# A change to a kernel

A Trainium2 kernel in Tile for eight cores. Each change is traced through the code before it is run; then its result is given, and at the end why.

## The inputs

From the reference program:

~~~python
D_MODEL = 1024
BATCH = 1
SEQ = 512
DEPTH = 1
CHUNK = 64
EPS = 1e-6
D_MIX = D_MODEL
ATT_HEADS = 8
ATT_KV_HEADS = 2
ATT_HEAD_DIM = 64
ATT_REP = ATT_HEADS // ATT_KV_HEADS
WINDOW = 128
WIN_CHUNKS = WINDOW // CHUNK
ATT_WIDTH = ATT_HEADS * ATT_HEAD_DIM
KV_WIDTH = ATT_KV_HEADS * ATT_HEAD_DIM
SGU_WIDTH = D_MIX - ATT_WIDTH
SGU_GROUPS = 4
SGU_GROUP_DIM = SGU_WIDTH // SGU_GROUPS
SGU_LEN = 128
IN_WIDTH = ATT_WIDTH + 2 * KV_WIDTH + 2 * SGU_WIDTH
PEER_HEADS = 8
N_KEYS = 128
N_EXPERTS = N_KEYS * N_KEYS
PEER_TOPK = 16
D_KEY = 256
D_HALF = D_KEY // 2
PEER_TOKEN_BLOCK = 128
kernel_name = "hybrid_swa_sink_gmlp_peer_block"
_drawn_inputs = setup_float32
def setup_float32(seed: int = 0) -> dict:
    key = jax.random.key(0)
    ks = jax.random.split(key, 20)
    D = D_MODEL
    nrm = lambda k, shape, s: jax.random.normal(k, shape, jnp.float32) * s
    gain = lambda k: 1.0 + nrm(k, (DEPTH, D), 0.05)
    return {
        "x": nrm(ks[0], (BATCH, SEQ, D), 1.0),
        "c": nrm(ks[1], (BATCH, D), 1.0),
        "w_ada": nrm(ks[2], (DEPTH, D, 6 * D), 0.5 * D ** -0.5),
        "b_ada": nrm(ks[3], (DEPTH, 6 * D), 0.01),
        "g_pre_mix": gain(ks[4]),
        "g_post_mix": gain(ks[5]),
        "g_pre_ffn": gain(ks[6]),
        "g_post_ffn": gain(ks[7]),
        "w_in": nrm(ks[8], (DEPTH, D, IN_WIDTH), D ** -0.5),
        "attn_sinks": nrm(ks[9], (DEPTH, ATT_HEADS), 1.0),
        "sgu_norm": 1.0 + nrm(ks[10], (DEPTH, SGU_WIDTH), 0.05),
        "sgu_w": nrm(ks[11], (DEPTH, SGU_GROUPS, SGU_LEN, SGU_LEN), SGU_LEN ** -0.5),
        "sgu_b": 1.0 + nrm(ks[12], (DEPTH, SGU_GROUPS, SGU_LEN), 0.1),
        "w_out": nrm(ks[13], (DEPTH, D_MIX, D), D_MIX ** -0.5),
        "peer_query": nrm(ks[14], (DEPTH, D, PEER_HEADS * D_KEY), D ** -0.5),
        "peer_keys": nrm(ks[15], (DEPTH, PEER_HEADS, 2, N_KEYS, D_HALF), D_HALF ** -0.5),
        "peer_down": nrm(ks[16], (DEPTH, N_EXPERTS, D), D ** -0.5),
        "peer_up": nrm(ks[17], (DEPTH, N_EXPERTS, D), D ** -0.5),
    }
def setup_float32(seed=0):
    import zlib
    import numpy as np
    out = dict(_drawn_inputs(seed))
    spreads = {}
    factors = {'g_post_ffn': 4.136, 'attn_sinks': 4.288}
    for name, (base, spread) in spreads.items():
        noise = np.random.default_rng([zlib.crc32(name.encode()), seed]).standard_normal(out[name].shape)
        drawn = base * np.exp(spread * noise) if base else spread * noise
        out[name] = __import__('jax').numpy.asarray(drawn.astype(out[name].dtype))
    for name, factor in factors.items():
        out[name] = (out[name] * factor).astype(out[name].dtype)
    return out
def setup_inputs():
    return {k: jnp.asarray(v).astype(jnp.bfloat16) for k, v in setup_float32(0).items()}
~~~

## The kernel

This version passes the check below. Parts that the changes do not touch are left out, as marked.

~~~python
import numpy as np
import ml_dtypes
from contextlib import ExitStack
import concourse.bass as bass
import concourse.tile as tile
from concourse import mybir
F32 = mybir.dt.float32
BF = mybir.dt.bfloat16
F16 = mybir.dt.float16
I32 = mybir.dt.int32
ACT = mybir.ActivationFunctionType
ALU = mybir.AluOpType
AX = mybir.AxisListType
ET = mybir.EngineType
CORES = ("core_a", "core_b", "hbm")
GROUPS = [list(range(8))]
EPS = 1e-6
MAGIC = 8388608.0
NLE = "natural_log_exp_and_others"
def input_shard_spec():
    return {
        "sgu_w": (None, None, "hbm", None),
        "sgu_b": (None, None, "hbm"),
        "peer_query": (None, None, CORES),
        "peer_keys": (None, CORES, None, None, None),
        "peer_down": (None, CORES, None),
        "peer_up": (None, CORES, None),
    }
def kernel(tc, ins, outs):
# ... lines 30 to 42 left out
    blk_d = nc.inline_tensor(blk_np, name="blk_c")
    sy, sc, gp, ve, te = nc.sync, nc.scalar, nc.gpsimd, nc.vector, nc.tensor
    pid = gp.partition_id()
    spid = sy.partition_id()
    with ExitStack() as stack:
        cst = stack.enter_context(tc.tile_pool(name="cst", bufs=1))
        psum = stack.enter_context(tc.tile_pool(name="psum", bufs=8, space=bass.MemoryType.PSUM))
        stack.enter_context(tc.manual_schedule(engines={ET.PE, ET.DVE, ET.Activation, ET.Pool, ET.SP}))
        def ps(name, dt=F32):
            return psum.tile([128, 512 if dt == F32 else 1024], dt, tag="ps", name=name)
        def T(pool, name, shape, dt, **kw):
            return pool.tile(shape, dt, name=name, **kw)
        downT = T(cst, "downT", [128, 8, 2048], BF)
        wq = T(cst, "wq", [128, 8, 256], BF)
        keysT = T(cst, "keysT", [128, 2, 128], BF)
        HK = (3, 5)
        hall = [T(cst, f"hall{hf}", [128, 8, HK[hf], 64], BF) for hf in range(2)]
        lall = T(cst, "lall", [128, 8, 8, 64], BF)
        ident = T(cst, "ident", [128, 128], F32)
        identb = T(cst, "identb", [128, 128], BF)
        ident16 = T(cst, "ident16", [128, 128], F16)
        iotab = T(cst, "iotab", [128, 128], BF)
        iotai = T(cst, "iotai", [128, 128], I32)
        selb = T(cst, "selb", [128, 4, 64], BF)
# ... lines 67 to 71 left out
        modall = T(cst, "modall", [128, 48], F32)
        modc = T(cst, "modc", [128, 48], F32)
        pc = T(cst, "pc", [128, 84], F32)
        scr = T(cst, "scr", [1, 8], F32)
        scrb = T(cst, "scrb", [1, 8], BF)
        gg2 = T(cst, "gg2", [128, 8], F32)
        x1T = T(cst, "x1T", [128, 8, 64], F32)
        h2h = [T(cst, f"h2h{hf}", [128, HK[hf], 64], BF) for hf in range(2)]
        h2l = T(cst, "h2l", [128, 8, 64], BF)
        x1f = T(cst, "x1f", [128, 3, 128], F32)
        ggf = T(cst, "ggf", [128, 128], F32)
        ggl = T(cst, "ggl", [64, 256], F32)
        fs = ExitStack()
        fr = fs.enter_context(tc.tile_pool(name="front", bufs=1))
# ... lines 86 to 88 left out
        ADA = ((0, 3), (24, 2), (40, 1))
        w_ada = [T(cst if e == 2 else fr, f"w_ada{e}", [128, 8, n * 128], BF) for e, (_, n) in enumerate(ADA)]
        wi_sv = T(fr, "wi_sv", [128, 8, 512], BF)
        wi_su = T(fr, "wi_su", [128, 8, 512], BF)
# ... lines 93 to 99 left out
        wo = ins["w_out"][0]
        def load_ada(e):
            c0, n = ADA[e]
            for k0 in (0, 4):
                sy.dma_start(out=w_ada[e][:, k0:k0 + 4, :],
                             in_=wa[:, k0:k0 + 4, bass.ds(spid * (n * 128) + c0 * 128, n * 128)])
        def load_wi(w, k0, k1, c0, c1):
            sy.dma_start(out=w[:, k0:k1, :], in_=wi[:, k0:k1, c0:c1])
        load_wi(wi_sv, 0, 4, 1280, 1792)
        wsn = T(fr, "wsn", [64, 4, 128], BF)
        wsr = T(fr, "wsr", [64, 4, 128], BF)
        sgw = ins["sgu_w"][0].rearrange("g i j -> i g j")
        sy.dma_start(out=wsr[:], in_=sgw)
        load_ada(0)
        load_wi(wi_sv, 4, 8, 1280, 1792)
        sy.dma_start(out=flags[:], in_=flags_d[bass.ds(spid, 1), :, :].rearrange("o p f -> (o p) f"))
        gains = ("g_pre_mix", "g_post_mix", "g_pre_ffn", "g_post_ffn")
        for i in (0, 1):
            sy.dma_start(out=prow[i * 8:i * 8 + 8, :], in_=col(ins[gains[i]][0]))
        load_wi(wi_qkv, 0, 3, 0, 768)
        dns = []
        def load_down(*parts):
            for i in parts:
                if i % 2 == 0:
                    dns.append(T(cst, f"dn{i // 2}", [128, 2, 1024], BF, tag="dn", bufs=5))
                sy.dma_start(out=dns[i // 2][:, i % 2, :], in_=ins["peer_down"][0, i * 128:i * 128 + 128, :])
        sc.dma_start(out=crow[:], in_=col(ins["c"][0]))
        sc.dma_start(out=prow[36:84, :], in_=col(ins["b_ada"][0]))
        sc.dma_start(out=prow[32:36, :], in_=col(ins["sgu_norm"][0]))
        for i in (2, 3):
            sc.dma_start(out=prow[i * 8:i * 8 + 8, :], in_=col(ins[gains[i]][0]))
        gp.dma_start(out=xt[64:128, :], in_=ins["x"][0, bass.ds(pid * 64, 64), :])
        gp.dma_start(out=xt[0:64, :], in_=ins["x"][0, bass.ds(((pid + 7) % 8) * 64, 64), :])
        gp.iota(iotai[:], [[1, 128]], base=0, channel_multiplier=0)
        iotap = T(fr, "iotap", [128, 1], I32)
        gp.iota(iotap[:], [[1, 1]], base=0, channel_multiplier=1)
        bB = T(fr, "bB", [128, 4, 64], F32)
        brow = T(fr, "brow", [1, 4, 64], BF)
        gp.dma_start(out=brow[:], in_=ins["sgu_b"][0:1])
# ... lines 139 to 151 left out
        sc.preload_act_table_set(NLE)
        def warm(n):
            pj = ps("pj")
            for _ in range(n):
                te.matmul(pj[:], onesb[:], junk[:], start=True, stop=True)
# ... lines 157 to 176 left out
        ve.tensor_copy(iotab[:], iotai[:])
        def mod_local(e):
            n = ADA[e][1]
            pm = ps("pm")
            pm3 = pm[:, 0:2 * n].rearrange("p (j e) -> p j e", e=2)
            for j in range(n):
                for k in range(8):
                    te.matmul(pm3[:, j, :], w_ada[e][:, k, j * 128:j * 128 + 128], cb[:, k, :],
                              start=(k == 0), stop=(k == 7))
            return pm3
        def mod_send(e, pm3):
            c0, n = ADA[e]
            ve.tensor_reduce(modl[e][:], pm3[:], AX.X, ALU.add)
            if e < 2:
                sy.dma_start(out=scr[:, e:e + 1], in_=modl[e][0:1, 0:1])
            dst = modall[:, c0:c0 + 8 * n].rearrange("p (r j) -> p r j", r=8)
            with tc.collective(replica_groups=GROUPS, shared_outs=[dst], sems=1, stream=f"mod{e}") as cc:
                inc = cc.remote_dma_broadcast_einops(dst, modl[e][:], remote_sem=cc.sems[0],
                                                     repeat="R p f -> S p R f")
                cc.wait_inc(cc.sems[0], inc, acquire=[dst])
        def mod_add(e):
            c0, n = ADA[e]
            s = slice(c0, c0 + 8 * n)
            ve.tensor_tensor(modc[:, s], modall[:, s], pc[:, 36 + c0:36 + c0 + 8 * n], ALU.add)
        ssx = T(fr, "ssx", [128, 4], F32)
        sqj = T(fr, "sqj", [128, 1024], BF)
        sc.activation(sqj[:], xt[:], ACT.Square, accum_out=ssx[:, 0:1])
        sc.activation(ssx[:, 1:2], ssx[:, 0:1], ACT.Ln, scale=1.0 / 1024, bias=epsT[:])
        sc.activation(ssx[:, 2:3], ssx[:, 1:2], ACT.Exp, scale=-0.5)
        pxT = ps("pxT", BF)
        pxT3 = pxT[:].rearrange("p (k t) -> p k t", k=8)
        for k in range(8):
            te.transpose(pxT3[:, k, :], xt[:, k * 128:k * 128 + 128], identb[:])
        pm0 = mod_local(0)
        dg = T(fr, "dg", [128, 128], F32)
        ve.tensor_scalar(dg[:], ident[:], ssx[:, 2:3], None, ALU.mult)
        mod_send(0, pm0)
        load_wi(wi_qkv, 3, 6, 0, 768)
        load_wi(wi_qkv, 6, 8, 0, 768)
        sy.dma_start(out=wi_su[:], in_=wi[:, :, 768:1280])
        load_ada(1)
        for n0, n1 in ((0, 512), (512, 768), (768, 1024)):
            sy.dma_start(out=w_out[:, 4:8, n0:n1], in_=wo[512:1024, n0:n1].rearrange("(g p) n -> p g n", p=128))
            for b in range(2):
                sy.dma_start(out=w_out[64 * b:64 * b + 64, 0:4, n0:n1],
                             in_=wo[256 * b:256 * b + 256, n0:n1].rearrange("(i c) n -> c i n", c=64))
        prs = ps("prs")
        te.matmul(prs[:, 0:128], onesf[:], dg[:], start=True, stop=True)
        pp2 = ps("pp2", BF)
        te.transpose(pp2[:, 0:84], prow[:], identb[0:84, 0:84])
        sc.copy(pc[:], pp2[:, 0:84])
        rsB = T(fr, "rsB", [128, 128], F32)
        ve.tensor_copy(rsB[:], prs[:, 0:128])
        xnT = T(fr, "xnT", [128, 8, 128], F32)
        ve.tensor_tensor(xnT[:], pxT3[:], rsB[:].unsqueeze(1).broadcast_to([128, 8, 128]), ALU.mult)
        sc.preload_act_table(ACT.Gelu)
        warm(6)
        mod_add(0)
        gs1 = T(fr, "gs1", [128, 8], F32)
        ve.scalar_tensor_tensor(gs1[:], modc[:, 8:16], 1.0, pc[:, 0:8], ALU.add, ALU.mult)
# ... lines 237 to 240 left out
        for k in range(8):
            if k in (2, 5, 7):
                sc.activation(h1[:, k, :], xnT[:, k, :], ACT.Identity, bias=modc[:, k:k + 1], scale=gs1[:, k:k + 1])
            else:
                ve.tensor_scalar(h1[:, k, :], xnT[:, k, :], gs1[:, k:k + 1], modc[:, k:k + 1], ALU.mult, ALU.add)
        xT = T(fr, "xT", [128, 8, 64], F32)
        sc.copy(xT[:], pxT3[:, :, 64:128])
# ... lines 248 to 251 left out
        ve.scalar_tensor_tensor(wsn[:, :, 64:128], wsr[:, :, 0:64], flags[0:64, 2:3], wsn[:, :, 64:128],
                                ALU.mult, ALU.add)
        ve.tensor_scalar(mrow[:, :, 0:64], mrow[:, :, 64:128], flags[0:1, 1:2], None, ALU.add)
        sink = T(fr, "sink", [128, 4], F32)
        ve.tensor_copy(sink[:], sinkb[:])
        nsink = T(fr, "nsink", [128, 4], F32)
        ve.tensor_scalar(nsink[:], sinkb[:], -1.0, None, ALU.mult)
        def proj_tok(dst, w):
            for k in range(8):
                te.matmul(dst, h1[:, k, :], w(k), start=(k == 0), stop=(k == 7))
        def proj_col(dst, w, t0):
            for k in range(8):
                te.matmul(dst, w(k), h1[:, k, t0:128], start=(k == 0), stop=(k == 7))
        state = {"i": 0}
        pds = {}
        def dtrans(n):
            for _ in range(n):
                i1 = state["i"]
                if i1 >= 16:
                    return
                state["i"] += 1
                pd = pds[i1] = ps("pd", BF)
                for k in range(8):
                    te.transpose(pd[:, k * 128:k * 128 + 128], dns[i1 // 2][:, i1 % 2, k * 128:k * 128 + 128],
                                 identb[:])
        def dcopy(i1, eng):
            dst = downT[:, :, i1 * 128:i1 * 128 + 128]
            src = pds.pop(i1)[:].rearrange("p (k e) -> p k e", k=8)
            if eng is sc:
                sc.copy(dst, src)
            else:
                ve.tensor_copy(dst, src)
        psv = ps("psv")
        proj_tok(psv[:], lambda k: wi_sv[:, k, :])
# ... lines 286 to 296 left out
        KS = ((0, 6), (6, 8))
# ... lines 298 to 354 left out
        mixed = T(fr, "mixed", [128, 4, 64], F32)
        for g in range(4):
            ve.scalar_tensor_tensor(mixed[:, g, :], pmx[:, g * 64:g * 64 + 64], pc[:, 32 + g:33 + g],
                                    bB[:, g, :], ALU.mult, ALU.add)
        mod_send(1, pm1)
        ch = ExitStack()
        cch = ch.enter_context(tc.collective(replica_groups=GROUPS, sems=3, stream="h2",
                                             shared_outs=[hall[0][:], hall[1][:], lall[:]]))
        load_down(*range(9))
        s3 = T(fr, "s3", [128, 64], F32)
        ve.tensor_copy(s3[:], px3[:, 0:64])
        ve.tensor_tensor(am[:, 6, :], am[:, 3, :], am[:, 5, :], ALU.add)
        ve.reciprocal(am[:, 7, :], am[:, 6, :])
        pn = T(fr, "pn", [128, 4, 128], F16)
        for i in range(4):
            ve.tensor_scalar(pn[:, i, :], pe[:, i, :], am[:, 7, i:i + 1], None, ALU.mult)
        uT = T(fr, "uT", [128, 4, 64], F32)
        sc.activation(uT[:], psu3[:], ACT.Gelu)
# ... lines 373 to 378 left out
        PT = T(fr, "PT", [128, 2, 4, 64], F16)
# ... lines 380 to 386 left out
        warm(1)
        ve.tensor_copy(cat[:, 0:4, :], pO[:, 0:256].rearrange("p (i q) -> p i q", i=4))
        bc8 = lambda ap: ap.unsqueeze(2).broadcast_to([128, ap.shape[1], 64])
        bct = lambda ap, n: ap.unsqueeze(1).broadcast_to([128, n, 64])
        H = (slice(0, HK[0]), slice(HK[0], 8))
        rst = T(fr, "rst", [128, 6, 64], F32)
        comb = T(fr, "comb", [128, 8, 3, 64], BF)
        mixg = T(fr, "mixg", [128, 8, 64], F32)
        mg2 = T(fr, "mg2", [128, 8, 64], F32)
        xg2 = T(fr, "xg2", [128, 8, 64], F32)
        tmp = T(fr, "tmp", [128, 8, 64], F32)
        tmp2 = T(fr, "tmp2", [128, 8, 64], F32)
        h2 = T(fr, "h2", [128, 8, 64], F32)
        gxT = T(fr, "gxT", [128, 8, 64], F32)
        gp.tensor_tensor(gxT[:], xT[:], bc8(gg1[:]), ALU.mult)
        pss1 = ps("pss1")
        for n0, n1 in ((0, 4), (4, 6), (6, 8)):
            pmix = ps("pmix")
            for n in range(n0, n1):
# ... lines 406 to 410 left out
            ve.tensor_tensor(mixg[:, h], pmix3[:], bc8(gg1[:, h]), ALU.mult)
            ve.tensor_tensor(comb[:, h, 2, :], pmix3[:], gxT[:, h], ALU.mult)
            sc.activation(comb[:, h, 1, :], mixg[:, h], ACT.Square)
            sc.activation(comb[:, h, 0, :], pmix3[:], ACT.Square)
        for k in range(8):
            te.matmul(pss1[:, 0:192], onesb[:], comb[:, k].rearrange("p v t -> p (v t)"), start=(k == 0), stop=(k == 7))
# ... lines 417 to 425 left out
        sc.activation(r1, r1, ACT.Exp, scale=-0.5)
# ... lines 427 to 434 left out
        sc.activation(r2, r2, ACT.Exp, scale=-0.5)
        for i1 in range(1, 9):
            dcopy(i1, sc)
        def gather(dst, src, i):
            inc = cch.remote_dma_broadcast_einops(
                dst[:].rearrange("p r k t -> p r (k t)"), src.rearrange("p k t -> p (k t)"),
                remote_sem=cch.sems[i], repeat="R p f -> S p R f")
            cch.wait_inc(cch.sems[i], inc, acquire=[dst[:]])
        for hf in range(2):
            h = H[hf]
            ve.tensor_tensor(tmp[:, h], mg2[:, h], bct(r1, HK[hf]), ALU.mult)
            ve.tensor_tensor(tmp[:, h], tmp[:, h], xg2[:, h], ALU.add)
            ve.tensor_tensor(tmp2[:, h], tmp[:, h], bct(r2, HK[hf]), ALU.mult)
            ve.tensor_tensor(h2h[hf][:], tmp2[:, h], bc8(sh2[:, h]), ALU.add)
            gather(hall[hf], h2h[hf][:], hf)
            if hf == 0:
                sy.dma_start(out=scrb[:, 2:3], in_=h2h[0][0:1, 0, 0:1])
                load_down(9)
        sy.dma_start(out=scrb[:, 0:1], in_=h2h[1][0:1, 0, 0:1])
        sy.dma_start(out=keysn[:], in_=ins["peer_keys"][0, 0].rearrange("q n d -> n q d"))
        sy.dma_start(out=wq[:], in_=ins["peer_query"][0].rearrange("(k p) n -> p k n", p=128))
        for hf in range(2):
            ve.tensor_tensor(h2[:, H[hf]], tmp2[:, H[hf]], bc8(sh2[:, H[hf]]), ALU.add)
            ve.tensor_tensor(h2l[:, H[hf]], h2[:, H[hf]], h2h[hf][:], ALU.subtract)
        gather(lall, h2l[:], 2)
        ch.close()
        sy.dma_start(out=scrb[:, 1:2], in_=lall[0:1, 0, 0, 0:1])
        load_ada(2)
        load_down(*range(10, 16))
        for hf in range(2):
            h = H[hf]
            ve.tensor_tensor(tmp[:, h], mixg[:, h], bct(r1, HK[hf]), ALU.mult)
            ve.tensor_tensor(x1T[:, h], tmp[:, h], xT[:, h], ALU.add)
        x1p = T(cst, "x1p", [128, 4, 16, 8], F32)
        ve.tensor_copy(x1p[:].rearrange("p m j c -> p c m j"), x1T[:].rearrange("p c (m j) -> p c m j", m=4))
        fs.close()
        bk = stack.enter_context(tc.tile_pool(name="back", bufs=1))
        up = T(bk, "up", [128, 16, 1024], BF)
        ga = T(bk, "ga", [128, 16, 512], BF)
        for hh in range(4):
            sy.dma_start(out=up[:, hh * 4:hh * 4 + 4, :],
                         in_=ins["peer_up"][0, hh * 512:hh * 512 + 512, :].rearrange("(a p) d -> p a d", p=128))
        sy.dma_start(out=selb[:], in_=sel_d[:, :].rearrange("p (c q) -> p c q", c=4))
        sy.dma_start(out=blk[:], in_=blk_d[:, :])
        def a_part(pa, i1, hf):
            for k in range(HK[hf]):
                te.matmul(pa[:].rearrange("p (r t) -> p r t", r=8),
                          downT[:, hf * HK[0] + k, i1 * 128:i1 * 128 + 128], hall[hf][:, :, k, :],
                          start=(hf == 0 and k == 0), stop=(hf == 1 and k == HK[1] - 1))
        pas = []
        def a_tile(i1):
            pa = pas[i1] if i1 < len(pas) else ps("pa")
            if i1 >= len(pas):
                a_part(pa, i1, 0)
            a_part(pa, i1, 1)
            sc.activation(ga[:, i1, :], pa[:], ACT.Gelu)
        sc.preload_act_table(ACT.Gelu)
        pas += [ps("pa") for _ in range(4)]
        for i1 in range(4):
            a_part(pas[i1], i1, 0)
        for i1 in range(3):
            a_part(pas[i1], i1, 1)
            sc.activation(ga[:, i1, :], pas[i1][:], ACT.Gelu)
        pkt = ps("pkt", BF)
        for j in range(2):
            te.transpose(pkt[:, j * 128:j * 128 + 128], keysn[:, j, :], identb[:])
        ve.tensor_copy(keysT[:], pkt[:, 0:256].rearrange("p (a n) -> p a n", a=2))
        def a_next(i1):
            nxt = state["i"]
            dtrans(1)
            a_tile(i1)
            if nxt < 16:
                dcopy(nxt, sc)
        qh = T(bk, "qh", [128, 2, 512], BF)
        ql = T(bk, "ql", [128, 2, 512], BF)
        pqs = [ps("pqq") for _ in range(2)]
        for e, hf in ((0, 0), (0, 1), (1, 0), (1, 1)):
            for k in range(8):
                hx = lall[:, :, k, :] if e else (hall[0][:, :, k, :] if k < HK[0] else hall[1][:, :, k - HK[0], :])
                te.matmul(pqs[hf][:].rearrange("p (r t) -> p r t", r=8), wq[:, k, hf * 128:hf * 128 + 128],
                          hx, start=(e == 0 and k == 0), stop=(e == 1 and k == 7))
        for hf in range(2):
            sc.copy(qh[:, hf, :], pqs[hf][:])
            ve.tensor_tensor(ql[:, hf, :], pqs[hf][:], qh[:, hf, :], ALU.subtract)
        sp = T(bk, "sp", [128, 4, 2, 128], F32, tag="act", bufs=2)
        L = T(bk, "L", [128, 2, 4, 2, 16], F32)
        sp2 = T(bk, "sp2", [128, 4, 2, 128], F32, tag="act", bufs=2)
        for hf in range(2):
            if hf:
                a_next(3)
            pss = ps("pss")
            for tt in range(4):
                for e, q in enumerate((qh, ql)):
                    te.matmul(pss[:, tt * 128:tt * 128 + 128], q[:, hf, tt * 128:tt * 128 + 128], keysT[:, hf, :],
                              start=(e == 0), stop=(e == 1))
            ve.scalar_tensor_tensor(sp[:, :, hf, :].bitcast(I32),
# ... lines 531 to 558 left out
        dlt = T(bk, "dlt", [128, 4, 50], F32)
        ve.tensor_tensor(dlt[:], cnd[:, 0], b50(cnd[:, 0, :, 0:1]), ALU.subtract)
        px1 = ps("px1")
        for m in range(3):
            te.transpose(px1[:, m * 128:m * 128 + 128], x1p[:, m].rearrange("p j c -> p (j c)"), ident[:])
        sc.copy(x1f[:], px1[:, 0:384].rearrange("p (m d) -> p m d", m=3))
        a_next(4)
        sc.preload_act_table_set(NLE)
        ex = T(bk, "ex", [128, 4, 50], F32)
        sc.activation(ex[:], dlt[:], ACT.Exp)
        sc.preload_act_table(ACT.Gelu)
        top = T(bk, "top", [128, 4, 16], F32)
        cr = T(bk, "cr", [128, 4, 50], F32)
# ... lines 572 to 583 left out
        Z = T(bk, "Z", [128, 2, 4], F32)
# ... lines 585 to 589 left out
        K = T(bk, "K", [128, 4, 16], F32)
# ... lines 591 to 602 left out
        ve.tensor_tensor(g0[:], K[:], ci[:], ALU.subtract)
        ve.tensor_scalar(cint[:, 0], ci[:], -1.0, None, ALU.add)
        ve.tensor_scalar(g0[:], g0[:], -1.0 / 64, 32.0 / 31, ALU.add, ALU.mult)
        ve.tensor_scalar(cint[:, 1], cint[:, 0], 7, None, ALU.logical_shift_right)
        ve.tensor_scalar(cint[:, 2], cint[:, 0], 127, None, ALU.bitwise_and)
        ve.tensor_tensor(sel3[:, :, 2, :], g0[:], Z[:, 1, :].unsqueeze(2).broadcast_to([128, 4, 16]), ALU.mult)
        ve.tensor_copy(sel3[:, :, 0:2, :].rearrange("p t v j -> p v t j"), cint[:, 1:3])
        a_next(5)
        a_next(6)
        a_next(7)
        a_next(8)
        pT = ps("pT")
        for tt in range(4):
            te.matmul(pT[0:48, tt * 128:tt * 128 + 128], sel3[:, tt].rearrange("p v j -> p (v j)"), identb[:],
                      start=True, stop=True)
        pks = T(bk, "pks", [48, 512], BF)
        ve.tensor_copy(pks[:], pT[0:48, :])
        pkr = T(bk, "pkr", [128, 3, 64], BF)
        with tc.collective(replica_groups=GROUPS, shared_outs=[pkr[:]], sems=1, stream="pk") as cc:
            inc = cc.remote_dma_broadcast_einops(pkr[:], pks[:], remote_sem=cc.sems[0],
                                                 rearrange="R (v j) (S t) -> S (R j) v t", sizes={"j": 16})
            cc.wait_inc(cc.sems[0], inc, acquire=[pkr[:]])
        grecv = []
        iota16 = T(bk, "iota16", [128, 128, 16], BF)
        gp.tensor_copy(iota16[:], iotab[:].unsqueeze(2).broadcast_to([128, 128, 16]))
        ohs = {}
        def hots(m):
            o2 = T(cst, f"o2_{m}", [128, 128, 16], BF, tag="dn", bufs=5)
            o1 = T(cst, f"o1_{m}", [128, 128, 16], BF, tag="dn", bufs=5)
            pick = lambda v: pkr[:, v, m * 16:m * 16 + 16].unsqueeze(1).broadcast_to([128, 128, 16])
            ve.tensor_tensor(o2[:], iota16[:], pick(1), ALU.is_equal)
            ve.tensor_tensor(o1[:], iota16[:], pick(0), ALU.is_equal)
            ve.tensor_tensor(o1[:], o1[:], pick(2), ALU.mult)
            ohs[m] = (o1, o2)
        def gates(m):
            gs = T(bk, f"gs{m}", [128, 128, 16], BF, tag="gs", bufs=2)
            gr = T(bk, f"gr{m}", [128, 8, 16, 16], BF)
            for t4 in range(4):
                pg = ps("pg")
                o1, o2 = ohs[m]
                for tt in range(4):
                    t = t4 * 4 + tt
                    te.matmul(pg[:, tt * 128:tt * 128 + 128], o2[:, :, t], o1[:, :, t], start=True, stop=True)
                sc.copy(gs[:, :, t4 * 4:t4 * 4 + 4].rearrange("p i t -> p t i"),
                        pg[:].rearrange("p (t i) -> p t i", t=4))
            with tc.collective(replica_groups=GROUPS, shared_outs=[gr[:]], sems=1, stream=f"g{m}") as cc:
                inc = cc.remote_dma_broadcast_einops(
                    gr[:].rearrange("p r i t -> p r (i t)"), gs[:].rearrange("p (s i) t -> p s (i t)", s=8),
                    remote_sem=cc.sems[0], rearrange="R p S f -> S p R f")
                cc.wait_inc(cc.sems[0], inc, acquire=[gr[:]])
            grecv.append(gr)
        yrecvs = []
        def acts(m):
            act = T(bk, f"act{m}", [128, 16, 8, 16], BF, tag="act", bufs=2)
            for i0, i2 in ((0, 12), (12, 16)) if m == 0 else ((0, 16),):
                ve.tensor_tensor(
                    act[:, i0:i2], ga[:, i0:i2].rearrange("p i (r t) -> p i r t", r=8)[:, :, :, m * 16:m * 16 + 16],
                    grecv[m][:, :, i0:i2].rearrange("p r i t -> p i r t"), ALU.mult)
            return act
        def y_tile(m, act, n0, n1, ysend, mid, eng=sc):
            py = ps("py")
            for i1 in range(16):
                te.matmul(py[:, 0:n1 - n0], act[:, i1].rearrange("p r t -> p (r t)"), up[:, i1, n0:n1],
                          start=(i1 == 0), stop=(i1 == 15))
                if i1 in mid:
                    mid[i1]()
            if eng is sc:
                sc.copy(ysend[:, n0:n1], py[:, 0:n1 - n0])
            else:
                ve.tensor_copy(ysend[:, n0:n1], py[:, 0:n1 - n0])
        def y_send(m, ysend, n0, n1):
            if m < 3:
                dst, src, pat = yrecvs[m][:], ysend[:], "R (S j) (c n) -> S (j c) R n"
            else:
                dst, src, pat = yrecvs[m][:, n0:n1], ysend[:, n0:n1], "R (S j) n -> S (R j) n"
            if m < 3:
                with tc.collective(replica_groups=GROUPS, shared_outs=[dst], sems=1, stream=f"y{m}") as cc:
                    inc = cc.remote_dma_broadcast_einops(dst, src, remote_sem=cc.sems[0], rearrange=pat, sizes={"c": 8})
                    cc.wait_inc(cc.sems[0], inc, acquire=[dst])
            else:
                cc, sem = lay["cc"], lay["cc"].sems[n0 > 0]
                inc = cc.remote_dma_broadcast_einops(dst, src, remote_sem=sem, rearrange=pat)
                cc.wait_inc(sem, inc, acquire=[dst])
        fsd = {}
        lay = {}
        def late():
            pxl = lay["x"] = ps("pxl")
            pgl = ps("pgl")
            for h in range(2):
                for dst, src in ((pgl, gge[:]), (pxl, x1p[:, 3])):
                    src4 = src.rearrange("p j (c h) -> p h j c", h=2)[:, h]
                    tmpc = T(bk, f"tc{h}{len(lay)}", [128, 64], F32, tag="tc", bufs=4)
                    lay[(h, len(lay))] = tmpc
                    ve.tensor_copy(tmpc[:].rearrange("p (j c) -> p j c", j=16), src4)
                    te.transpose(dst[0:64, h * 128:h * 128 + 128], tmpc[:], ident[:])
            sc.copy(ggl[:], pgl[0:64, 0:256])
        def final_a(m):
            yrecv = yrecvs[m]
            fsm = T(bk, f"fsm{m}", [128, 4], F32)
            if m < 3:
                yo = T(bk, f"yo{m}", [128, 128], F32, tag="yo", bufs=1)[:]
                ve.tensor_reduce(yo, yrecv[:].rearrange("p r n -> p n r"), AX.X, ALU.add)
                np_, gf = 128, ggf
            else:
                yo = ps("po")[0:64, 0:256]
                for c in range(4):
                    te.matmul(yo, selb[:, c, :], yrecv[:, c * 256:c * 256 + 256], start=(c == 0), stop=(c == 3))
                    if c == 2:
                        late()
                np_, gf = 64, ggl
            w = yo.shape[1]
            ysq = T(bk, f"ysq{m}", [np_, w], F32, tag=f"ysq{np_}", bufs=1)
            sc.activation(ysq[:], yo, ACT.Square, accum_out=fsm[0:np_, 0:1])
            fy = T(bk, f"fy{m}", [np_, w], F32, tag=f"fy{np_}", bufs=1)
            ve.tensor_tensor(fy[:], yo, gf[:], ALU.mult)
            fsd[m] = (fsm, fy)
        def final_b(m):
            fsm, fy = fsd[m]
            nb = 8 if m < 3 else 4
            n, w = 16 * nb, 1024 // nb
            pss_ = ps("pss_")
            te.matmul(pss_[0:n, 0:1], blk[0:n, 0:128] if m < 3 else blk[0:64, 128:192], fsm[0:n, 0:1],
                      start=True, stop=True)
            sc.activation(fsm[0:n, 1:2], pss_[0:n, 0:1], ACT.Ln, scale=1.0 / 1024, bias=epsT[0:n, :])
            sc.activation(fsm[0:n, 2:3], fsm[0:n, 1:2], ACT.Exp, scale=-0.5)
            fin = T(bk, f"fin{m}", [n, w], BF, tag=f"fin{n}", bufs=2 if m < 3 else 1)
            ve.scalar_tensor_tensor(fin[:], fy[:], fsm[0:n, 2:3], x1f[:, m, :] if m < 3 else lay["x"][0:64, 0:256],
                                    ALU.mult, ALU.add)
            dst = out[0].rearrange("(r m j) (c d) -> m (j c) r d", m=4, j=16, c=nb)[m]
            if m < 3:
                fall = T(bk, f"fall{m}", [128, 8, 128], BF, tag="fall", bufs=2)
                with tc.collective(replica_groups=GROUPS, shared_outs=[fall[:]], sems=1, stream=f"f{m}") as cc:
                    inc = cc.remote_dma_broadcast_einops(fall[:], fin[:], remote_sem=cc.sems[0],
                                                         repeat="R p n -> S p R n")
                    cc.wait_inc(cc.sems[0], inc, acquire=[fall[:]])
                sy.dma_start(out=dst, in_=fall[:])
            else:
                cc, fall = lay["cc"], lay["fall"]
                for i in range(2):
                    s = slice(32 * i, 32 * i + 32)
                    inc = cc.remote_dma_broadcast_einops(fall[s], fin[s], remote_sem=cc.sems[2 + i],
                                                         repeat="R p n -> S p R n")
                    cc.wait_inc(cc.sems[2 + i], inc, acquire=[fall[s]])
                for i in range(2):
                    s = slice(32 * i, 32 * i + 32)
                    sy.dma_start(out=dst[s], in_=fall[s])
                lay["block"].close()
        hots(0)
        pm2 = mod_local(2)
        a_next(9)
        a_next(10)
        hots(1)
        mod_send(2, pm2)
        a_next(11)
        gates(0)
        hots(2)
        a_next(12)
        a_next(13)
        gates(1)
        hots(3)
        a_next(14)
        gates(2)
        a_next(15)
        act = acts(0)
        sc.preload_act_table_set(NLE)
        nxt = None
        for m in range(4):
            ysend = T(bk, f"ysend{m}", [128, 1024], BF, tag="ysend", bufs=2)
            yrecvs.append(T(bk, f"yrecv{m}", [128, 1024] if m == 3 else [128, 8, 128], BF, tag="yrecv", bufs=2))
            if m < 3:
                nxt = acts(m + 1)
            if m == 0:
                mod_add(2)
                ve.tensor_tensor(gg2[:], modc[:, 40:48], pc[:, 24:32], ALU.mult)
                gge = T(cst, "gge", [128, 16, 8], F32)
                ve.tensor_copy(gge[:], gg2[:].unsqueeze(1).broadcast_to([128, 16, 8]))
            mid = {11: lambda: final_a(m - 1), 15: lambda: final_b(m - 1)} if m else {}
            y_tile(m, act, 0, 512, ysend, mid)
            if m == 0:
                gates(3)
# ... lines 783 to 785 left out
            if m < 3:
                y_tile(m, act, 512, 1024, ysend, {})
                y_send(m, ysend, 0, 1024)
            else:
                lay["fall"] = T(bk, "fall3", [128, 8, 256], BF, tag="gs", bufs=2)
                lay["block"] = ExitStack()
                lay["cc"] = lay["block"].enter_context(tc.collective(
                    replica_groups=GROUPS, sems=4, stream="end",
                    shared_outs=[yrecvs[3][:], lay["fall"][0:64]]))
                y_tile(m, act, 512, 768, ysend, {})
                y_send(m, ysend, 0, 768)
                y_tile(m, act, 768, 896, ysend, {}, ve)
                y_tile(m, act, 896, 1024, ysend, {})
                y_send(m, ysend, 768, 1024)
            act = nxt
        final_a(3)
        final_b(3)
~~~

## The check

Each version is built for the chip and then run in the instruction-level simulator with its race detector on. The run must end, and the outputs must be finite and agree with the reference within bounds. A version can fail by a data race, a semaphore race, a deadlock, NaN or inf, wrong values, a read of memory that it has not written, or a refusal by the build. The simulator fills memory that was never written with NaN and refuses most reads of bytes that still belong to an earlier tile. Tile gives a tile its slot at its first write; tiles of one tag take their slots in the order in which the code first writes them, while other ready work may be reordered; a deadlock over slots is found when the kernel is built. The race detector takes semaphore waits and drains, with what follows from them, as order. Queue order serves between TensorE's matmuls and transposes, except in the row-tile case below; on another engine it does not order a compute instruction's write after an earlier compute instruction's read, whatever the distance. It also counts as data races, when nothing orders them, two engines on one PSUM bank and 32-partition quadrant, reads included; two matmuls from different row tiles of one tiling mode into one bank and quadrant; and two Pool instructions in which different Q7 cores both read or both write the same 16 partitions, the cores being counted from each operand's start partition. A wait on an engine's compute instruction covers its earlier compute instructions. Most reads of SBUF or PSUM bytes last written under another tensor's name are refused, padding included.

## Change 1, to the kernel above

~~~diff
--- before.py
+++ after.py
@@ -57,7 +57,10 @@
         keysT = T(cst, "keysT", [128, 2, 128], BF)
         HK = (3, 5)
         hall = [T(cst, f"hall{hf}", [128, 8, HK[hf], 64], BF) for hf in range(2)]
-        lall = T(cst, "lall", [128, 8, 8, 64], BF)
+        lall = [T(cst, f"lall{e}", [128, 8, 4, 64], BF, tag=f"g{e}", bufs=1) for e in range(2)]
+        hallP = [T(cst, f"hallP{e}", [128, 8, 4, 64], BF, tag=f"g{2 + e}", bufs=1) for e in range(2)]
+        h2 = T(cst, "h2", [128, 8, 64], F32)
+        h2P = T(cst, "h2P", [128, 8, 64], BF)
         ident = T(cst, "ident", [128, 128], F32)
         identb = T(cst, "identb", [128, 128], BF)
         ident16 = T(cst, "ident16", [128, 128], F16)
@@ -75,7 +78,6 @@
         scr = T(cst, "scr", [1, 8], F32)
         scrb = T(cst, "scrb", [1, 8], BF)
         gg2 = T(cst, "gg2", [128, 8], F32)
-        x1T = T(cst, "x1T", [128, 8, 64], F32)
         h2h = [T(cst, f"h2h{hf}", [128, HK[hf], 64], BF) for hf in range(2)]
         h2l = T(cst, "h2l", [128, 8, 64], BF)
         x1f = T(cst, "x1f", [128, 3, 128], F32)
@@ -118,6 +120,13 @@
             sy.dma_start(out=prow[i * 8:i * 8 + 8, :], in_=col(ins[gains[i]][0]))
         load_wi(wi_qkv, 0, 3, 0, 768)
         dns = []
+        def load_blocks(i, n):
+            if i % 2 == 0:
+                dns.append(T(cst, f"dn{i // 2}", [128, 2, 1024], BF, tag="dn", bufs=5))
+            dst = dns[i // 2][:, i % 2:i % 2 + n, :].rearrange("p h (a d) -> p (h a) d", a=4)
+            src = ins["peer_down"][0, i * 128:i * 128 + n * 128, :].rearrange("(b i) d -> i b d", i=32)
+            for q in range(4):
+                sy.dma_start(out=dst[32 * q:32 * q + 32], in_=src[:, :, 256 * q:256 * q + 256])
         def load_down(*parts):
             for i in parts:
                 if i % 2 == 0:
@@ -199,7 +208,7 @@
             s = slice(c0, c0 + 8 * n)
             ve.tensor_tensor(modc[:, s], modall[:, s], pc[:, 36 + c0:36 + c0 + 8 * n], ALU.add)
         ssx = T(fr, "ssx", [128, 4], F32)
-        sqj = T(fr, "sqj", [128, 1024], BF)
+        sqj = T(fr, "sqj", [128, 1024], BF, tag="t2", bufs=1)
         sc.activation(sqj[:], xt[:], ACT.Square, accum_out=ssx[:, 0:1])
         sc.activation(ssx[:, 1:2], ssx[:, 0:1], ACT.Ln, scale=1.0 / 1024, bias=epsT[:])
         sc.activation(ssx[:, 2:3], ssx[:, 1:2], ACT.Exp, scale=-0.5)
@@ -227,7 +236,7 @@
         sc.copy(pc[:], pp2[:, 0:84])
         rsB = T(fr, "rsB", [128, 128], F32)
         ve.tensor_copy(rsB[:], prs[:, 0:128])
-        xnT = T(fr, "xnT", [128, 8, 128], F32)
+        xnT = T(fr, "xnT", [128, 8, 128], F32, tag="t4", bufs=1)
         ve.tensor_tensor(xnT[:], pxT3[:], rsB[:].unsqueeze(1).broadcast_to([128, 8, 128]), ALU.mult)
         sc.preload_act_table(ACT.Gelu)
         warm(6)
@@ -267,13 +276,15 @@
         def dtrans(n):
             for _ in range(n):
                 i1 = state["i"]
-                if i1 >= 16:
-                    return
                 state["i"] += 1
                 pd = pds[i1] = ps("pd", BF)
                 for k in range(8):
                     te.transpose(pd[:, k * 128:k * 128 + 128], dns[i1 // 2][:, i1 % 2, k * 128:k * 128 + 128],
                                  identb[:])
+        def dblocks(*tiles):
+            for i1 in tiles:
+                ve.transpose(downT[:, :, i1 * 128:i1 * 128 + 128].rearrange("p k (a i) -> p a k i", a=4),
+                             dns[i1 // 2][:, i1 % 2, :].rearrange("p (a k j) -> p a k j", a=4, k=8))
         def dcopy(i1, eng):
             dst = downT[:, :, i1 * 128:i1 * 128 + 128]
             src = pds.pop(i1)[:].rearrange("p (k e) -> p k e", k=8)
@@ -358,8 +369,8 @@
                                     bB[:, g, :], ALU.mult, ALU.add)
         mod_send(1, pm1)
         ch = ExitStack()
-        cch = ch.enter_context(tc.collective(replica_groups=GROUPS, sems=3, stream="h2",
-                                             shared_outs=[hall[0][:], hall[1][:], lall[:]]))
+        cch = ch.enter_context(tc.collective(replica_groups=GROUPS, sems=6, stream="h2",
+                                             shared_outs=[t[:] for t in hall + lall + hallP]))
         load_down(*range(9))
         s3 = T(fr, "s3", [128, 64], F32)
         ve.tensor_copy(s3[:], px3[:, 0:64])
@@ -390,13 +401,13 @@
         bct = lambda ap, n: ap.unsqueeze(1).broadcast_to([128, n, 64])
         H = (slice(0, HK[0]), slice(HK[0], 8))
         rst = T(fr, "rst", [128, 6, 64], F32)
-        comb = T(fr, "comb", [128, 8, 3, 64], BF)
+        comb = T(fr, "comb", [128, 8, 3, 64], BF, tag="t4", bufs=1)
         mixg = T(fr, "mixg", [128, 8, 64], F32)
         mg2 = T(fr, "mg2", [128, 8, 64], F32)
         xg2 = T(fr, "xg2", [128, 8, 64], F32)
-        tmp = T(fr, "tmp", [128, 8, 64], F32)
+        tmp = T(fr, "tmp", [128, 8, 64], F32, tag="t2", bufs=1)
         tmp2 = T(fr, "tmp2", [128, 8, 64], F32)
-        h2 = T(fr, "h2", [128, 8, 64], F32)
+        x1T = T(fr, "x1T", [128, 8, 64], F32)
         gxT = T(fr, "gxT", [128, 8, 64], F32)
         gp.tensor_tensor(gxT[:], xT[:], bc8(gg1[:]), ALU.mult)
         pss1 = ps("pss1")
@@ -449,18 +460,25 @@
             gather(hall[hf], h2h[hf][:], hf)
             if hf == 0:
                 sy.dma_start(out=scrb[:, 2:3], in_=h2h[0][0:1, 0, 0:1])
-                load_down(9)
+                load_blocks(9, 1)
         sy.dma_start(out=scrb[:, 0:1], in_=h2h[1][0:1, 0, 0:1])
         sy.dma_start(out=keysn[:], in_=ins["peer_keys"][0, 0].rearrange("q n d -> n q d"))
         sy.dma_start(out=wq[:], in_=ins["peer_query"][0].rearrange("(k p) n -> p k n", p=128))
         for hf in range(2):
             ve.tensor_tensor(h2[:, H[hf]], tmp2[:, H[hf]], bc8(sh2[:, H[hf]]), ALU.add)
             ve.tensor_tensor(h2l[:, H[hf]], h2[:, H[hf]], h2h[hf][:], ALU.subtract)
-        gather(lall, h2l[:], 2)
+        for i in (10, 12, 14):
+            load_blocks(i, 2)
+        for e in range(2):
+            gather(lall[e], h2l[:, 4 * e:4 * e + 4, :], 2 + e)
+        for q in range(4):
+            for a in range(4):
+                gp.tensor_copy(h2P[32 * q:32 * q + 32, a:8:4, :], h2[32 * a:32 * a + 32, 2 * q:2 * q + 2, :])
+        for e in range(2):
+            gather(hallP[e], h2P[:, 4 * e:4 * e + 4, :], 4 + e)
         ch.close()
-        sy.dma_start(out=scrb[:, 1:2], in_=lall[0:1, 0, 0, 0:1])
+        sy.dma_start(out=scrb[:, 1:2], in_=hallP[1][0:1, 0, 0, 0:1])
         load_ada(2)
-        load_down(*range(10, 16))
         for hf in range(2):
             h = H[hf]
             ve.tensor_tensor(tmp[:, h], mixg[:, h], bct(r1, HK[hf]), ALU.mult)
@@ -484,9 +502,14 @@
         pas = []
         def a_tile(i1):
             pa = pas[i1] if i1 < len(pas) else ps("pa")
-            if i1 >= len(pas):
+            if i1 >= len(pas) and i1 < 9:
                 a_part(pa, i1, 0)
-            a_part(pa, i1, 1)
+            if i1 < 9:
+                a_part(pa, i1, 1)
+            else:
+                for k in range(8):
+                    te.matmul(pa[:].rearrange("p (r t) -> p r t", r=8), downT[:, k, i1 * 128:i1 * 128 + 128],
+                              hallP[k // 4][:, :, k % 4, :], start=(k == 0), stop=(k == 7))
             sc.activation(ga[:, i1, :], pa[:], ACT.Gelu)
         sc.preload_act_table(ACT.Gelu)
         pas += [ps("pa") for _ in range(4)]
@@ -495,22 +518,18 @@
         for i1 in range(3):
             a_part(pas[i1], i1, 1)
             sc.activation(ga[:, i1, :], pas[i1][:], ACT.Gelu)
+        dblocks(9, 10, 11)
         pkt = ps("pkt", BF)
         for j in range(2):
             te.transpose(pkt[:, j * 128:j * 128 + 128], keysn[:, j, :], identb[:])
         ve.tensor_copy(keysT[:], pkt[:, 0:256].rearrange("p (a n) -> p a n", a=2))
-        def a_next(i1):
-            nxt = state["i"]
-            dtrans(1)
-            a_tile(i1)
-            if nxt < 16:
-                dcopy(nxt, sc)
+        dblocks(12, 13)
         qh = T(bk, "qh", [128, 2, 512], BF)
         ql = T(bk, "ql", [128, 2, 512], BF)
         pqs = [ps("pqq") for _ in range(2)]
         for e, hf in ((0, 0), (0, 1), (1, 0), (1, 1)):
             for k in range(8):
-                hx = lall[:, :, k, :] if e else (hall[0][:, :, k, :] if k < HK[0] else hall[1][:, :, k - HK[0], :])
+                hx = lall[k // 4][:, :, k % 4, :] if e else (hall[0][:, :, k, :] if k < HK[0] else hall[1][:, :, k - HK[0], :])
                 te.matmul(pqs[hf][:].rearrange("p (r t) -> p r t", r=8), wq[:, k, hf * 128:hf * 128 + 128],
                           hx, start=(e == 0 and k == 0), stop=(e == 1 and k == 7))
         for hf in range(2):
@@ -521,7 +540,7 @@
         sp2 = T(bk, "sp2", [128, 4, 2, 128], F32, tag="act", bufs=2)
         for hf in range(2):
             if hf:
-                a_next(3)
+                a_tile(3)
             pss = ps("pss")
             for tt in range(4):
                 for e, q in enumerate((qh, ql)):
@@ -562,7 +581,7 @@
         for m in range(3):
             te.transpose(px1[:, m * 128:m * 128 + 128], x1p[:, m].rearrange("p j c -> p (j c)"), ident[:])
         sc.copy(x1f[:], px1[:, 0:384].rearrange("p (m d) -> p m d", m=3))
-        a_next(4)
+        a_tile(4)
         sc.preload_act_table_set(NLE)
         ex = T(bk, "ex", [128, 4, 50], F32)
         sc.activation(ex[:], dlt[:], ACT.Exp)
@@ -607,10 +626,8 @@
         ve.tensor_scalar(cint[:, 2], cint[:, 0], 127, None, ALU.bitwise_and)
         ve.tensor_tensor(sel3[:, :, 2, :], g0[:], Z[:, 1, :].unsqueeze(2).broadcast_to([128, 4, 16]), ALU.mult)
         ve.tensor_copy(sel3[:, :, 0:2, :].rearrange("p t v j -> p v t j"), cint[:, 1:3])
-        a_next(5)
-        a_next(6)
-        a_next(7)
-        a_next(8)
+        for i1 in range(5, 11):
+            a_tile(i1)
         pT = ps("pT")
         for tt in range(4):
             te.matmul(pT[0:48, tt * 128:tt * 128 + 128], sel3[:, tt].rearrange("p v j -> p (v j)"), identb[:],
@@ -636,7 +653,7 @@
             ohs[m] = (o1, o2)
         def gates(m):
             gs = T(bk, f"gs{m}", [128, 128, 16], BF, tag="gs", bufs=2)
-            gr = T(bk, f"gr{m}", [128, 8, 16, 16], BF)
+            gr = T(cst, f"gr{m}", [128, 8, 16, 16], BF, tag=f"g{m}", bufs=1)
             for t4 in range(4):
                 pg = ps("pg")
                 o1, o2 = ohs[m]
@@ -747,23 +764,22 @@
                     s = slice(32 * i, 32 * i + 32)
                     sy.dma_start(out=dst[s], in_=fall[s])
                 lay["block"].close()
+        dblocks(14, 15)
         hots(0)
         pm2 = mod_local(2)
-        a_next(9)
-        a_next(10)
+        a_tile(11)
+        a_tile(12)
         hots(1)
         mod_send(2, pm2)
-        a_next(11)
+        a_tile(13)
         gates(0)
         hots(2)
-        a_next(12)
-        a_next(13)
+        a_tile(14)
         gates(1)
+        act = acts(0)
         hots(3)
-        a_next(14)
+        a_tile(15)
         gates(2)
-        a_next(15)
-        act = acts(0)
         sc.preload_act_table_set(NLE)
         nxt = None
         for m in range(4):
~~~

### Trace

**Step 1. The hunks, in order.**
1. `lall` becomes two tiles [128, 8, 4, 64] under tags `g0`, `g1`. `hallP` adds two more under `g2`, `g3`. `h2` moves into `cst` and `h2P` is new.
2. `x1T` leaves `cst`.
3. `load_blocks` is new: it writes `dn` tiles with rows laid out per quadrant.
4. `sqj` takes tag `t2` in `front`.
5. `xnT` takes tag `t4`.
6. `dtrans` loses its guard; `dblocks` (VectorE transposes) is new.
7. The h2 collective has six semaphores and six shared outputs.
8. `comb` shares `t4`, `tmp` shares `t2`, and `x1T` moves into `front`.
9. Tiles 9 to 15 load through `load_blocks`; `lall` is gathered in halves; sixteen Pool copies fill `h2P`, then two more gathers run; the `scrb` read moves to `hallP[1]`.
10. `a_tile` takes `hallP` for tiles 9 and up.
11. `a_next` goes; `dblocks(9, 10, 11)` and `dblocks(12, 13)` arrive; `hx` indexes the halves.
12. `a_next` calls become `a_tile` calls, for 3, 4 and 5 to 10.
13. `gr{m}` moves to `cst` under tag `g{m}`.
14. The tail is reordered: `dblocks(14, 15)`, `a_tile` 11 to 15, and `acts(0)` now sits between `gates(1)` and `hots(3)`.

**Step 2. Does the block layout match `h2P`?** `load_blocks` gives dn[32q+i, h, 256a+d] = down[128·tile+32a+i, 256q+d]. The transpose views the free axis as (a, k, j) with j = 32 and writes `p a k i`. Hence downT[32q+j, k, 32a+i] holds expert 32a+i, feature 256q+32k+j.

The matching activation for chunk k on partition 32q+j is feature 128·(2q + k//4) + 32·(k%4) + j. In `h2` that is partition 32·(k%4)+j, column 2q + k//4. The copy `h2P[32 * q:32 * q + 32, a:8:4, :]` from `h2[32 * a:32 * a + 32, 2 * q:2 * q + 2, :]` puts columns 2q and 2q+1 at k = a and a+4. Checks: q=0, a=0 gives k=0 from column 0 and k=4 from column 1; q=2, a=1 gives k=1 and 5 from columns 4 and 5; q=3, a=3 gives k=3 and 7 from columns 6 and 7. All agree, and the sixteen copies cover all of `h2P`. `hallP[k // 4][:, :, k % 4, :]` then picks the same k.

The Trainium skill's VectorE page says the VectorE transpose works in independent 32×32 blocks into SBUF, which is exactly what this layout needs. Operands are BF16 SBUF tiles over 128 partitions, with dims 4, 8, 32.

**Step 3. Do the Pool copies race on cores?** Both operands of every copy start at a multiple of 32 and span 32 partitions, so cores 0 and 1 take the first and second 16 each time. Two copies reading the same `h2` partitions use the same core for each half; so do two writing the same `h2P` partitions. `h2` comes from VectorE, so no Pool core reads another Pool core's bytes. The full-width Pool instruction on `gxT` touches other bytes, and the copies wait on `h2`, which follows from `comb` and so from `gxT`. No conflict is visible here.

**Step 4. Do the gathers keep their semaphores apart?** `hall` uses 0 and 1, `lall` uses 2 and 3 (`2 + e`), `hallP` uses 4 and 5 (`4 + e`). With `sems=6` each has one increment stream and one wait. All six destinations are in `shared_outs`. The `lall` and `hallP` sources are slices of four adjacent k, so `p k t -> p (k t)` is one run of 256 elements.

**Step 5. `dn` slots, five of 4096 bytes.** dn0 to dn4 hold tiles 0 to 9. Tile 9 goes into the second half of dn4, which `load_down(*range(9))` created at i=8. dn5, dn6 and dn7 then take the slots of dn0, dn1 and dn2, whose transposes serve tiles 0 to 5, copied by `dcopy` up to 8 before these loads. The `dtrans` calls for 0 to 8 lie in left-out lines; `dcopy(i1, sc)` for 1 to 8 shows they happened.

Next in tag order come o2_0 (dn3's slot), o1_0 (dn4's, after `dblocks(9, 10, 11)`), o2_1 (dn5's), o1_1 (dn6's, after `dblocks(12, 13)`) and o2_2 (dn7's, after `dblocks(14, 15)`). Each VectorE reader precedes the hot that reuses its slot. o1_2 waits for gates(0), which precedes `hots(2)`; o2_3 and o1_3 wait for gates(0) and gates(1), both before `hots(3)`. No cycle.

**Step 6. Tags `g0` to `g3`.** Both users are 8·4·64·2 = 4096 and 8·16·16·2 = 4096 bytes. gr0 and gr1 follow the last `lall` reads, which are the `pqs` matmuls. gr2 would overwrite `hallP[0]`, last read by `a_tile(15)`; `gates(2)` stands after that call. gr3 comes later still. The `scrb` read of `hallP[1]` is early on the SP queue.

**Step 7. `t2`, `t4` and space.** `sqj` and `tmp` are 2048 bytes each; `xnT` is 4096 and `comb` 3072. The printed uses of `sqj` and `xnT` end well before `tmp` and `comb` start. `x1T` is last read by the `x1p` copy, before `fs.close()`. Per partition `cst` grows by 9216 bytes (8192 for `hallP`, 1024 for `h2P`; `h2` replaces `x1T`) beyond the unchanged `lall` total. `front` shrinks by 2048 + 3072 = 5120 and `back` by 16384. The front phase grows 4096 and the back phase falls 7168; the totals cannot be formed from the printed lines.

**Step 8. The moved `acts(0)`: is every `ga` block written by then?** `ga` is [128, 16, 512]; block i1 is written only by `sc.activation(ga[:, i1, :], ...)`. Before the tail, blocks 0 to 2 come from the explicit loop, 3 and 4 from single calls, 5 to 10 from the loop. The tail gives 11, 12, 13, then `a_tile(14)`, `gates(1)`, `act = acts(0)`, `hots(3)`, and only then `a_tile(15)`.

For m = 0, `acts` runs the ranges `((0, 12), (12, 16))`. The first reads blocks 0 to 11, all written. The second reads `ga[:, i0:i2]` with i0=12, i2=16, so blocks 12, 13, 14 and 15. Block 15 has no writer at this point.

Could the order be rescued? `acts(0)` is a direct call, not a lambda kept for later. Dependencies follow the access history at issue, so the VectorE multiply has no producer to wait for on block 15, and the later ScalarE write becomes a write after read behind it. Under `manual_schedule` with VectorE and ScalarE listed, program order stands as well. No earlier line fills `ga`: it is a fresh tile of `back`, opened after `fs.close()`, so block 15 is either untouched memory or bytes last written under a front tile's name.

**Step 9. The other places after that.** `acts(1)` to `acts(3)` run after `a_tile(15)` and would see the whole of `ga`. `grecv[0]` exists by `acts(0)`, since `gates(0)` appended it. The `act` tag's two slots belonged to `sp` and `sp2`, whose top-k work is earlier.

**Step 10. Weighing.** The layout, slots and semaphores hold as far as printed. The second multiply of `acts(0)` reads `ga[:, 15, :]` before its only writer, on every schedule. The simulator should refuse that read or meet unwritten NaN there, before any output is compared. The front pool's extra 4096 bytes are a lesser doubt about the build. The forecast is a read of memory not yet written under that tile's name.

Verdict before the run: it reads memory that it has not written, or goes out of bounds (chance of passing: 3 in 100).

### Result

The version read memory that it had not written, or went out of bounds.

~~~text
concourse.bass_interp.WorkerFailure: Worker process crashed during simulation: 2 (exit code 1), 3 (exit code 1), 5 (exit code 1), 6 (exit code 1), 7 (exit code 1), 8 (exit code 1)
Worker 2 raised RuntimeError: Attempt to read data for sbuf tensor ga_867 (id: 114) accessed memory that's potentially conflicting with
- w_out_152 (line 54, id: 49)
(The other workers' errors are in this exception's `raised`, and on stderr.)
~~~

## Trying a fix

Step 8 found this fault. The refused read of ga_867 is the second multiply of `acts(0)`, over blocks 12 to 15; block 15 still holds bytes of w_out_152. `a_tile(15)` must precede it; moving that call up keeps `acts(0)` ahead of `hots(3)`.

~~~diff
--- before.py
+++ after.py
@@ -777,7 +777,7 @@
         a_tile(14)
         gates(1)
+        a_tile(15)
         act = acts(0)
         hots(3)
-        a_tile(15)
         gates(2)
         sc.preload_act_table_set(NLE)
~~~

Every block of `ga` now has its writer before `acts(0)`, and `downT` for tile 15 comes from the earlier `dblocks(14, 15)`. `gates(2)` still follows the last read of `hallP[0]`, and no allocation or total changes. The remaining risk is a fault the crash hid: the Pool copies, the block layout, or the reuse of `g0` to `g3` by remote writes. Those looked sound, so passing is likely. Chance of passing: 84 in 100.

The patched version passed the check.

The run confirms that the moved `a_tile(15)` ends the refused read and that no second fault showed in the check; the patched version was not run on a chip. The patch cures the fault, and `acts(0)` stays ahead of `hots(3)`. The second multiply of `acts(0)`, and `hots(3)` behind it on VectorE, now wait for the Gelu of tile 15; the first multiply reads only blocks 0 to 11 and does not need it. Moving `acts(0)` below `a_tile(15)` would be another place to mend.

## Why change 1 failed

The rule comes from the check: most reads of SBUF or PSUM bytes last written under another tensor's name are refused. Tile cannot help, because its tracking follows the accesses already traced, and no write of block 15 had been. In the original kernel `a_next(15)` preceded `act = acts(0)`.

A chip would be harmed (not run): leftover bytes would multiply the gates of block 15 for m = 0 and enter `y_tile` as wrong values.

The trace in hindsight. Step 8 decided it: it listed the writers of `ga` call by call and found that block 15 had none before the read. The program was built and ran, so the space doubt of step 7 is settled, as is the absence of a deadlock over the slots of steps 5 and 6. The patched version passes with the `h2P` layout of step 2 and the Pool copies of step 3 untouched. Step 10 misnamed one number: by step 7's own count the `front` pool shrinks by 5120 bytes, and it is `cst` and `front` together that grow by 4096. Steps 3, 5 and 7 leaned on left-out lines: how `r1` follows from `comb`, the `dtrans` calls, and the remaining uses of `sqj` and `xnT`.

To carry over. When a consumer is moved up past one of several producers that each fill a slice of one tile, list every slice it reads and find each slice's writer above the new place; Tile's tracking cannot wait for a write not yet traced.
